# FFN weight low parts by accumulating DMA: source of the accumulate, release of the raw weight ring, chunk order of the down projection

A Trainium2 kernel in raw Bass, reviewed for correctness before it was run.

## The reference

~~~python
import math
import jax
import jax.numpy as jnp
from jax import lax
import numpy as np
D_MODEL = 2048
BATCH = 1
SEQ = 256
DEPTH = 2
N_MIXERS = 2
N_HEADS = 8
HEAD_DIM = 128
V_DIM = 2 * HEAD_DIM
ATTN_WIDTH = N_HEADS * V_DIM
DIFF_QKV_COLS = 2 * N_HEADS * HEAD_DIM * 2 + N_HEADS * V_DIM
SW_GROUPS = ((128, 1), (512, 4), (2048, 16))
N_SW_GROUPS = len(SW_GROUPS)
SW_STEPS = 128
SW_GROUP_COLS = 2 * N_HEADS * HEAD_DIM + N_HEADS * V_DIM
BLOCK = 128
NUM_BUCKETS = 32
MAX_DISTANCE = 2048
D_FF = 5632
CONV_WIDTH = 3
EPS = 1e-6
NEG = -1e30
N_DIFF_LAYERS = (DEPTH + 1) // 2
N_DIL_LAYERS = DEPTH // 2
kernel_name = "hybrid_diffattn_dilated_convffn"
def rmsnorm(x, g):
    xf = x.astype(jnp.float32)
    y = xf * lax.rsqrt(jnp.mean(xf * xf, axis=-1, keepdims=True) + EPS)
    return (y * g.astype(jnp.float32)).astype(x.dtype)
def t5_bucket(dist):
    max_exact = NUM_BUCKETS // 2
    n = jnp.maximum(dist, 0)
    nf = jnp.maximum(n, 1).astype(jnp.float32)
    large = max_exact + (jnp.log(nf / max_exact) / math.log(MAX_DISTANCE / max_exact)
                         * (NUM_BUCKETS - max_exact)).astype(jnp.int32)
    large = jnp.minimum(large, NUM_BUCKETS - 1)
    return jnp.where(n < max_exact, n, large)
def diff_attention(h, w_qkv, q_gain, k_gain, lam, subln_g, w_o, rel_bias, layer_idx):
    B, S, _ = h.shape
    qkv = h @ w_qkv
    nqk = 2 * N_HEADS * HEAD_DIM
    q, k, v = jnp.split(qkv, [nqk, 2 * nqk], axis=-1)
    q = rmsnorm(q.reshape(B, S, N_HEADS, 2, HEAD_DIM), q_gain)
    k = rmsnorm(k.reshape(B, S, N_HEADS, 2, HEAD_DIM), k_gain)
    v = v.reshape(B, S, N_HEADS, V_DIM)
    lam_init = 0.8 - 0.6 * math.exp(-0.3 * layer_idx)
    lf = lam.astype(jnp.float32)
    lam_full = jnp.exp(jnp.sum(lf[0] * lf[1])) - jnp.exp(jnp.sum(lf[2] * lf[3])) + lam_init
    scale = HEAD_DIM ** -0.5
    nq = S // BLOCK
    q_blocks = q.reshape(B, nq, BLOCK, N_HEADS, 2, HEAD_DIM).transpose(1, 0, 2, 3, 4, 5)
    k_pos = jnp.arange(S)
    def block_fn(args):
        qb, start = args
        q_pos = start + jnp.arange(BLOCK)
        dist = q_pos[:, None] - k_pos[None, :]
        bias = jnp.moveaxis(rel_bias[t5_bucket(dist)], -1, 0).astype(jnp.float32)
        logits = jnp.einsum('bqhme,bkhme->bhmqk', qb, k).astype(jnp.float32) * scale + bias[:, None]
        logits = jnp.where(dist >= 0, logits, NEG)
        p = jax.nn.softmax(logits, axis=-1)
        a = p[:, :, 0] - lam_full * p[:, :, 1]
        return jnp.einsum('bhqk,bkhe->bqhe', a.astype(v.dtype), v)
    o = lax.map(block_fn, (q_blocks, jnp.arange(nq, dtype=jnp.int32) * BLOCK))
    o = o.transpose(1, 0, 2, 3, 4).reshape(B, S, N_HEADS, V_DIM)
    o = rmsnorm(o, subln_g) * (1.0 - lam_init)
    return o.reshape(B, S, ATTN_WIDTH) @ w_o
def dilated_attention(h, w_qkv, q_gain, k_gain, w_o, rel_bias):
    B, S, _ = h.shape
    qkv = (h @ w_qkv).reshape(B, S, N_SW_GROUPS, SW_GROUP_COLS)
    nqk = N_HEADS * HEAD_DIM
    scale = HEAD_DIM ** -0.5
    a_idx = jnp.arange(BLOCK)
    b_idx = jnp.arange(2 * BLOCK)
    dist_sub = a_idx[:, None] + BLOCK - b_idx[None, :]
    in_window = (dist_sub >= 0) & (dist_sub <= SW_STEPS)
    outs, lses = [], []
    for g, (window, dil) in enumerate(SW_GROUPS):
        q, k, v = jnp.split(qkv[:, :, g], [nqk, 2 * nqk], axis=-1)
        q = rmsnorm(q.reshape(B, S, N_HEADS, HEAD_DIM), q_gain[g])
        k = rmsnorm(k.reshape(B, S, N_HEADS, HEAD_DIM), k_gain[g])
        v = v.reshape(B, S, N_HEADS, V_DIM)
        L = S // dil
        nb = -(-L // BLOCK)
        Lp = nb * BLOCK
        def to_blocks(t):
            e = t.shape[-1]
            t = t.reshape(B, L, dil, N_HEADS, e)
            t = jnp.pad(t, ((0, 0), (0, Lp - L), (0, 0), (0, 0), (0, 0)))
            return t.reshape(B, nb, BLOCK, dil, N_HEADS, e)
        def with_prev(t):
            prev = jnp.pad(t[:, :-1], ((0, 0), (1, 0), (0, 0), (0, 0), (0, 0), (0, 0)))
            return jnp.concatenate([prev, t], axis=2)
        qb = to_blocks(q)
        kk = with_prev(to_blocks(k))
        vv = with_prev(to_blocks(v))
        bias = jnp.moveaxis(rel_bias[t5_bucket(dist_sub * dil)], -1, 0).astype(jnp.float32)
        key_valid = (jnp.arange(nb)[:, None] * BLOCK - BLOCK + b_idx[None, :]) >= 0
        mask = in_window[None] & key_valid[:, None, :]
        logits = jnp.einsum('bnqrhe,bnkrhe->bnrhqk', qb, kk).astype(jnp.float32) * scale + bias
        logits = jnp.where(mask[None, :, None, None], logits, NEG)
        m = jnp.max(logits, axis=-1, keepdims=True)
        p = jnp.exp(logits - m)
        l = jnp.sum(p, axis=-1, keepdims=True)
        o = jnp.einsum('bnrhqk,bnkrhe->bnqrhe', (p / l).astype(v.dtype), vv)
        lse = (m + jnp.log(l))[..., 0]
        o = o.reshape(B, Lp, dil, N_HEADS, V_DIM)[:, :L].reshape(B, S, N_HEADS, V_DIM)
        lse = lse.transpose(0, 1, 4, 2, 3).reshape(B, Lp, dil, N_HEADS)[:, :L].reshape(B, S, N_HEADS)
        outs.append(o)
        lses.append(lse)
    alpha = jax.nn.softmax(jnp.stack(lses, axis=0), axis=0)
    o = alpha[0][..., None] * outs[0] + alpha[1][..., None] * outs[1] + alpha[2][..., None] * outs[2]
    return o.astype(h.dtype).reshape(B, S, ATTN_WIDTH) @ w_o
def conv_ffn(h, w_up, conv_w, conv_b, w_down):
    u = h @ w_up
    c = u.shape[-1]
    u = lax.conv_general_dilated(u, conv_w[:, None, :].astype(u.dtype), window_strides=(1,),
                                 padding=[(CONV_WIDTH - 1, 0)],
                                 dimension_numbers=('NWC', 'WIO', 'NWC'),
                                 feature_group_count=c) + conv_b
    gate, val = jnp.split(u, 2, axis=-1)
    return (jax.nn.silu(gate) * val) @ w_down
def setup_inputs(seed: int = 0) -> dict:
    key = jax.random.key(seed)
    ks = jax.random.split(key, 20)
    f32 = jnp.float32
    nrm = lambda k, shape, s: jax.random.normal(k, shape, f32) * s
    gain = lambda k, shape: 1.0 + 0.02 * jax.random.normal(k, shape, f32)
    return {
        "x": jax.random.normal(ks[0], (BATCH, SEQ, D_MODEL), f32),
        "rel_bias": nrm(ks[1], (NUM_BUCKETS, N_HEADS), 0.2),
        "ln_mix": gain(ks[2], (DEPTH, D_MODEL)),
        "ln_ffn": gain(ks[3], (DEPTH, D_MODEL)),
        "a_w_qkv": nrm(ks[4], (N_DIFF_LAYERS, D_MODEL, DIFF_QKV_COLS), D_MODEL ** -0.5),
        "a_q_norm": gain(ks[5], (N_DIFF_LAYERS, HEAD_DIM)),
        "a_k_norm": gain(ks[6], (N_DIFF_LAYERS, HEAD_DIM)),
        "a_lambda": nrm(ks[7], (N_DIFF_LAYERS, 4, HEAD_DIM), 0.1),
        "a_subln": gain(ks[8], (N_DIFF_LAYERS, V_DIM)),
        "a_w_o": nrm(ks[9], (N_DIFF_LAYERS, ATTN_WIDTH, D_MODEL), ATTN_WIDTH ** -0.5),
        "b_w_qkv": nrm(ks[10], (N_DIL_LAYERS, D_MODEL, N_SW_GROUPS * SW_GROUP_COLS), D_MODEL ** -0.5),
        "b_q_norm": gain(ks[11], (N_DIL_LAYERS, N_SW_GROUPS, HEAD_DIM)),
        "b_k_norm": gain(ks[12], (N_DIL_LAYERS, N_SW_GROUPS, HEAD_DIM)),
        "b_w_o": nrm(ks[13], (N_DIL_LAYERS, ATTN_WIDTH, D_MODEL), ATTN_WIDTH ** -0.5),
        "f_w_up": nrm(ks[14], (DEPTH, D_MODEL, 2 * D_FF), D_MODEL ** -0.5),
        "f_conv_w": nrm(ks[15], (DEPTH, CONV_WIDTH, 2 * D_FF), CONV_WIDTH ** -0.5),
        "f_conv_b": nrm(ks[16], (DEPTH, 2 * D_FF), 0.02),
        "f_w_down": nrm(ks[17], (DEPTH, D_FF, D_MODEL), D_FF ** -0.5),
    }
def reference(x, rel_bias, ln_mix, ln_ffn, a_w_qkv, a_q_norm, a_k_norm, a_lambda, a_subln, a_w_o,
              b_w_qkv, b_q_norm, b_k_norm, b_w_o, f_w_up, f_conv_w, f_conv_b, f_w_down):
    h = x
    for i in range(DEPTH):
        y = rmsnorm(h, ln_mix[i])
        j = i // N_MIXERS
        if i % N_MIXERS == 0:
            h = h + diff_attention(y, a_w_qkv[j], a_q_norm[j], a_k_norm[j], a_lambda[j],
                                   a_subln[j], a_w_o[j], rel_bias, i)
        else:
            h = h + dilated_attention(y, b_w_qkv[j], b_q_norm[j], b_k_norm[j], b_w_o[j], rel_bias)
        h = h + conv_ffn(rmsnorm(h, ln_ffn[i]), f_w_up[i], f_conv_w[i], f_conv_b[i], f_w_down[i])
    return h
_drawn_inputs = setup_inputs
def setup_inputs(seed=0):
    import zlib
    import numpy as np
    out = dict(_drawn_inputs(seed))
    spreads = {}
    factors = {'ln_ffn': 3.289,
     'a_q_norm': 3.63,
     'a_k_norm': 4.001,
     'a_subln': 3.91,
     'b_q_norm': 23.109,
     'b_k_norm': 25.391,
     'f_conv_b': 3.319}
    for name, (base, spread) in spreads.items():
        noise = np.random.default_rng([zlib.crc32(name.encode()), seed]).standard_normal(out[name].shape)
        drawn = base * np.exp(spread * noise) if base else spread * noise
        out[name] = jnp.asarray(drawn.astype(out[name].dtype))
    for name, factor in factors.items():
        out[name] = (out[name] * factor).astype(out[name].dtype)
    return out
~~~

## The kernel before

This version passed the check below.

Parts that the change does not touch are left out, as marked.

~~~python
import math
from contextlib import ExitStack
import numpy as np
import concourse.bass as bass
from concourse import mybir
F32 = mybir.dt.float32
F32R = mybir.dt.float32r
I32 = mybir.dt.int32
ALU = mybir.AluOpType
ACT = mybir.ActivationFunctionType
AX = mybir.AxisListType
P = 128
SEQ, D = 256, 2048
M = SEQ // P
KB = D // P
H, HD, VD = 8, 128, 256
F = 5632
FB = F // P
EPS = 1e-6
SCALE = HD ** -0.5
BUCKETS, MAX_DISTANCE = 32, 2048
GROUPS = ((128, 1), (512, 4), (2048, 16))
G = len(GROUPS)
MASKED = -1e30
LAM_INIT = 0.8 - 0.6 * math.exp(-0.3 * 0)
W = 2048
SLOTS = 4
LEAD = 2
TWO = (("std", 0), ("std", 1), ("std", 2), ("std", 3), ("one", 4), ("std", 5), ("sum", 4), ("one", 6), ("sum", 6), ("std", 7))
THREE = (("std", 0), ("std", 1), ("std", 2), ("one", 4), ("std", 3), ("sum", 4), ("one", 5), ("sum", 5), ("one", 6), ("sum", 6),
         ("std", 7))
FOUR = (("std", 0), ("std", 1), ("std", 2), ("one", 4), ("one", 5), ("sum", 4), ("sum", 5), ("one", 6), ("one", 7), ("sum", 6),
        ("sum", 7), ("std", 3))
MIXED = (4, 5, 6, 7)
X_MIXED = (3, 3, 4, 3)
UP_BY_DMA = (2,)
DOWN_BY_DMA = ()
PAIRS, HALVES = FB // 2, 2
UP_ENTRIES = [THREE if 0 < t < FB // 4 - 1 else TWO for t in range(FB // 4)]
def down_pass(plain, groups):
    order = [("std", j) for j in range(plain)]
    j = plain
    for size in groups:
        order += [("one", j), ("std", j + 1), ("sum", j)] + [("std", j + i) for i in range(2, size)]
        j += size
    order += [("std", i) for i in range(j, PAIRS)]
    assert sorted(j for what, j in order if what != "sum") == list(range(PAIRS))
    return order
DOWN_ENTRIES = [(what, p, j) for p, form in enumerate(((6, (2, 2, 3, 3, 2, 3)), (3, (3, 2, 2, 3, 3, 2, 3)))) for what, j in down_pass(*form)]
B_ENTRIES = tuple(("all", j) for j in range(4)) + FOUR
MIX_PAIRS, H_MIX = len(MIXED), 2
B_ONES = [e for e, (what, j) in enumerate(B_ENTRIES) if what == "one"]
B_SUMS = [e for e, (what, j) in enumerate(B_ENTRIES) if what == "sum"]
A_ENTRIES = tuple(("all", j) for j in range(4)) + (
    ("std", 0), ("std", 1), ("std", 2), ("one", 4), ("std", 3), ("one", 5), ("sum", 4), ("sum", 5), ("one", 6), ("sum", 6),
    ("std", 7))
OUT_IN_HALVES = tuple(("left", j) for j in range(8)) + tuple(("right", j) for j in range(8))
OUT_IN_QUARTERS = (tuple(("left", j) for j in range(6)) + (("third", 0), ("third", 1), ("third", 2), ("left", 6), ("left", 7), ("third", 3))
                   + tuple(("fourth", i) for i in range(4)))
A_PAIRS = H // 2
A_ONES = [e for e, (what, j) in enumerate(A_ENTRIES) if what == "one"]
A_SUMS = [A_ENTRIES.index(("sum", A_ENTRIES[e][1])) for e in A_ONES]
A_PAIR, B_HEAD, OUT, UP_BLOCKS, DOWN = len(A_ENTRIES), len(B_ENTRIES), 16, FB // 4, len(DOWN_ENTRIES)
UP_FIRST = [sum(len(e) for e in UP_ENTRIES[:t]) for t in range(UP_BLOCKS + 1)]
UP_ALL = [entry for entries in UP_ENTRIES for entry in entries]
# ... lines 66 to 73 left out
END = DN0[1] + DOWN
def up_entry(c):
    for first, end in zip(UP0, DN0):
        if first <= c < end:
            return c - first
    return None
def down_entry(c):
    for first in DN0:
        if first <= c < first + DOWN:
            return c - first
    return None
def kind(c):
# ... lines 86 to 92 left out
    return "std" if e is None else UP_ALL[e][0]
def by_dma(c):
    if up_entry(c) is not None:
        t = max(t for t in range(UP_BLOCKS) if UP_FIRST[t] <= up_entry(c))
# ... lines 97 to 108 left out
def landed(c):
    return 16 * sum(loads_of(i) for i in range(c % SLOTS, c + 1, SLOTS))
def lows(c):
    return sum(not by_dma(i) for i in range(c + 1))
def sums(c):
    return sum(kind(i) == "sum" for i in range(c + 1))
DMA_LOWS = [c for c in range(END) if by_dma(c)]
DOWN_FAST = [e for e, (what, p, j) in enumerate(DOWN_ENTRIES) if what == "one"]
DOWN_LAST_ONE = [max(e for e in DOWN_FAST if DOWN_ENTRIES[e][1] == p) for p in range(HALVES)]
DOWN_END = [max(e for e, entry in enumerate(DOWN_ENTRIES) if entry[1] == p) for p in range(HALVES)]
H_BLOCKS = 2 * UP_BLOCKS
# ... lines 120 to 124 left out
BLOCK_FIRST = [min(e for e in range(DOWN) if h_block(e) == b) for b in range(H_BLOCKS)]
BLOCK_LAST = [max(e for e in range(DOWN) if h_block(e) == b) for b in range(H_BLOCKS)]
SPLIT_AT = [None] * 3 + [5] + [BLOCK_LAST[b - 2] + 4 for b in range(4, H_BLOCKS)]
G_MIX, G_FFN, G_AQ, G_AK, G_BQ, G_BK, G_SUB = 0, 32, 64, 65, 66, 69, 72
GAINS = 74
ROW = 384
A_STEPS = (2, 3, 5, 6, 8)
A_LAST_STEPS = (2, 3, 5, 6, 7)
A_BETWEEN = (True, True, False, False, False)
A_LAST_BETWEEN = (True, True, False, True, False)
B_STEPS = (2, 3, 5, 6)
B_LAST_STEPS = (1, 2, 4, 5)
B_ADD_AT = (4, 6, 7)
B_AHEAD = (0, B_STEPS[0], B_STEPS[1] + 1)
PHASE = 14336
MAGIC = 0x5F3759DF
NEWTON = 3
WARM, KEEP_WARM = 11, 6
# ... lines 143 to 158 left out
class Chain:
    def __init__(self, engine, sem):
        self.engine, self.sem, self.n = engine, sem, 0
    def step(self, instruction):
        instruction.then_inc(self.sem, 1)
        self.n += 1
    def settle(self):
        self.engine.wait_ge(self.sem, self.n)
def trunk(nc, x, rel_bias, ln_mix, ln_ffn, a_w_qkv, a_q_norm, a_k_norm, a_lambda, a_subln, a_w_o,
          b_w_qkv, b_q_norm, b_k_norm, b_w_o, f_w_up, f_conv_w, f_conv_b, f_w_down,
          identity, onehot, masks, out):
    bias_rows = nc.dram_tensor("bias_rows", (H, ROW), F32)
    bias_wide = nc.dram_tensor("bias_wide", (P, H, ROW), F32)
    with ExitStack() as ctx:
        def sb(name, shape, dt=F32):
            return ctx.enter_context(nc.sbuf_tensor(name, shape, dt))
        def sem(name):
            return ctx.enter_context(nc.semaphore(name))
# ... lines 177 to 186 left out
        psum = ctx.enter_context(nc.psum_tensor("psum", [P, 8, 512], F32))
# ... lines 188 to 244 left out
        (
            ident_in, onehot_in, rel_in, lam_in, mix_gain_in, ffn_gain_in, small_gain_in, conv_in
        ) = (sem(n) for n in (
            "ident_in", "onehot_in", "rel_in", "lam_in", "mix_gain_in", "ffn_gain_in", "small_gain_in",
            "conv_in"))
        (
            pe_setup, bias_rows_made, bias_rows_out, bias_wide_out, a_row_in, b_mask_in,
            gains_ready, lam_prod, lam_exp, lam_ready, consts_ready, rel_ones
        ) = (sem(n) for n in (
            "pe_setup", "bias_rows_made", "bias_rows_out", "bias_wide_out", "a_row_in",
            "b_mask_in", "gains_ready", "lam_prod", "lam_exp", "lam_ready", "consts_ready", "rel_ones"))
        w_in = [sem(f"w_in{s}") for s in range(SLOTS)]
        w_piece_in = [sem(f"w_piece_in{i}") for i in range(4)]
        hi_ready, lo_ready, used = sem("w_hi_ready"), sem("w_lo_ready"), sem("w_used")
        sum_ready, lo_negated = sem("w_sum_ready"), sem("w_lo_negated")
        lo_added = [sem(f"w_lo_added{i}") for i in range(2)]
        mix_ready, mix_hi, mix_lo = sem("mix_ready"), sem("mix_hi"), sem("mix_lo")
        p1_out, p6_out, combined, u_summed = sem("p1_out"), sem("p6_out"), sem("combined"), sem("u_summed")
        dve_chain = sem("dve_chain")
        warm_ready, piece_hi, piece_lo = sem("warm_ready"), sem("w_piece_hi"), sem("w_piece_lo")
        r_add, r_sq, r_rstd = (sem(n) for n in ("r_add", "r_sq", "r_rstd"))
        xT_ps, xT_hi, xT_lo = sem("xT_ps"), sem("xT_hi"), sem("xT_lo")
        xs_hi, xs_lo = sem("xs_hi"), sem("xs_lo")
        (a_p1_out, a_p6_out, a_combined, a_summed, a_sq_ready, a_qkn, a_tqk, a_qT_ready, a_kT_ready, a_v_ready,
         a_scores, a_lg_ready, a_nmx_ready, a_probs, a_diff, a_ta, a_aT_ready, a_pv, a_osq_ready, a_o_rstd, a_on, a_to,
         a_oT_act, a_oT_dve) = (sem(n) for n in (
             "a_p1_out", "a_p6_out", "a_combined", "a_summed", "a_sq_ready", "a_qkn", "a_tqk", "a_qT_ready", "a_kT_ready",
             "a_v_ready", "a_scores", "a_lg_ready", "a_nmx_ready", "a_probs", "a_diff", "a_ta", "a_aT_ready",
             "a_pv", "a_osq_ready", "a_o_rstd", "a_on", "a_to", "a_oT_act", "a_oT_dve"))
        (b_raw_act, b_raw_dve, b_sq_ready, b_qkn, b_vheld, b_tqk, b_qT_ready, b_kT_ready, b_scores, b_row_in, b_bias_ready,
         b_lg_ready, b_nmx, b_exp, b_rden, b_probs, b_tp, b_pT_act, b_pT_dve, b_pv, b_oT_act,
# ... lines 276 to 288 left out
        block = ctx.enter_context(nc.Block())
        def at_least(engine, s, value):
            if not (isinstance(value, int) and value <= 0):
                engine.wait_ge(s, value)
        def xT_bank(n, k):
            if n == 0:
# ... lines 295 to 302 left out
        def up_bank(layer, odd, tile=0):
            return 4 * ((odd + layer) % 2) + 2 * tile
        def down_bank(layer, p):
            return 4 * ((1 - layer + p) % 2)
        def mixes_made(layer, f):
            return len(DOWN_FAST) * layer + f + 1
        def out_bank(half):
            return 4 - 4 * half
        def block_of(prev, b):
            return bass.ds(prev * 4 + b, 1)
        def tiles_of(ring, slot):
            return ring[:, slot, :].rearrange("p (i c) -> p i c", i=4)
        def lo_made(engine, c):
            if by_dma(c):
                n = DMA_LOWS.index(c)
                engine.wait_ge(lo_added[n % 2], 16 * (n // 2 + 1))
            else:
                at_least(engine, lo_ready, lows(c))
        def chunk_used(engine, c):
            engine.wait_ge(used, c + 1)
        @block.sync
        def _(sp):
            def load_x(q):
                cols = slice(512 * q, 512 * (q + 1))
                src = x[0].rearrange("(m p) d -> p m d", p=P)[:, :, cols]
                sp.dma_start(resid[:, :, cols], src).then_inc(x_in[q], 16)
            def free_slot(c):
                lo_made(sp, c - SLOTS)
            def load_a_pair(c, p):
                for e, (what, j) in enumerate(A_ENTRIES):
                    if what == "sum":
                        continue
                    first = p == 0 and e < 4
                    if first:
                        if e == 2:
                            sp.wait_ge(w_piece_in[3], 16)
                        if e == 3:
                            sp.wait_ge(w_in[1], landed(c + 1))
                        load_x(e)
                        if e == 2:
                            sp.wait_ge(x_in[1], 16)
                        if e == 3:
                            sp.wait_ge(w_in[2], landed(c + 2))
                    free_slot(c + e)
                    slot = (c + e) % SLOTS
# ... lines 348 to 350 left out
                    if first and e == 0:
                        for i in range(4):
                            sp.dma_start(w_raw[:, slot, 512 * i:512 * (i + 1)],
                                         rows[P * i:P * (i + 1), v_cols]).then_inc(w_piece_in[i], 16)
                    elif what == "all":
                        sp.dma_start(tiles_of(w_raw, slot),
                                     rows[:, v_cols].rearrange("(k p) c -> p k c", p=P)).then_inc(w_in[slot], 16)
                    else:
                        for g, tiles in enumerate((slice(1, 3), slice(0, 4, 3))):
                            for s in range(2):
                                at = 2048 * s + 256 * (2 * p + g)
                                sp.dma_start(tiles_of(w_raw, slot)[:, tiles, 256 * s:256 * (s + 1)],
                                             rows[:, at:at + 256].rearrange("(k p) c -> p k c", p=P)).then_inc(w_in[slot], 16)
            def load_b_head(c, h):
                pieces = ((0, HD, 0), (HD, HD, 1024), (256, VD, 2048))
                for e, (what, j) in enumerate(B_ENTRIES):
# ... lines 367 to 372 left out
                    for at, n, first in pieces:
                        if what == "all":
                            cols = rows[:, :, 4096 * 2 + first:4096 * 2 + first + H * n][:, :, bass.ts(h, n)]
                            sp.dma_start(tiles_of(w_raw, slot)[:, :, at:at + n], cols).then_inc(w_in[slot], 16)
                        else:
                            for g, tiles in enumerate((slice(1, 3), slice(0, 4, 3))):
                                cols = rows[:, :, 4096 * g + first:4096 * g + first + H * n][:, :, bass.ts(h, n)]
                                sp.dma_start(tiles_of(w_raw, slot)[:, tiles, at:at + n], cols).then_inc(w_in[slot], 16)
            def load_out(c, w, entries):
                first = {"left": 0, "right": 1024, "third": 1024, "fourth": 1536}
                for e, (what, j) in enumerate(entries):
                    slot = (c + e) % SLOTS
                    free_slot(c + e)
                    tall, wide = (256, 1024) if what in ("left", "right") else (512, 512)
                    src = w[0, tall * j:tall * (j + 1), first[what]:first[what] + wide].rearrange("(k p) c -> p k c", p=P)
                    dst = w_raw[:, slot, :].rearrange("p (k c) -> p k c", c=wide)
                    sp.dma_start(dst, src).then_inc(w_in[slot], 16)
            def load_up_block(layer, c, t):
                for e, (what, j) in enumerate(UP_ENTRIES[t]):
                    if what == "sum":
                        continue
                    slot = (c + e) % SLOTS
                    free_slot(c + e)
                    rows = f_w_up[layer, 256 * j:256 * (j + 1), :].rearrange("(k p) c -> p k c", p=P)
                    dst = tiles_of(w_raw, slot)
                    sp.dma_start(dst[:, 1:3, :], rows[:, :, 0:F][:, :, bass.ts(t, 512)]).then_inc(w_in[slot], 16)
                    sp.dma_start(dst[:, 0::3, :], rows[:, :, F:2 * F][:, :, bass.ts(t, 512)]).then_inc(w_in[slot], 16)
            def load_ffn(layer):
                c = UP0[layer]
                for t in range(UP_BLOCKS):
                    load_up_block(layer, c + UP_FIRST[t], t)
                c = DN0[layer]
                for e, (what, p, j) in enumerate(DOWN_ENTRIES):
                    if what == "sum":
                        continue
                    slot = (c + e) % SLOTS
                    free_slot(c + e)
                    rows = f_w_down[layer, 256 * j:256 * (j + 1), 1024 * p:1024 * (p + 1)].rearrange(
                        "(k p) c -> p k c", p=P)
                    dst = tiles_of(w_raw, slot)
                    sp.dma_start(dst[:, 1:3, :], rows[:, :, 0:512]).then_inc(w_in[slot], 16)
                    sp.dma_start(dst[:, 0::3, :], rows[:, :, 512:1024]).then_inc(w_in[slot], 16)
            for p in range(A_PAIRS):
                load_a_pair(A0 + p * A_PAIR, p)
            load_out(AO0, a_w_o, OUT_IN_QUARTERS)
            load_ffn(0)
            for h in range(H):
                load_b_head(B0 + h * B_HEAD, h)
            load_out(BO0, b_w_o, OUT_IN_HALVES)
            load_ffn(1)
            for q in range(2):
                sp.wait_ge(r_add, 12 + q + 1)
                sp.dma_start(out[0].rearrange("(m p) d -> p m d", p=P)[:, :, 512 * q:512 * (q + 1)],
                             resid[:, :, 512 * q:512 * (q + 1)]).then_inc(out_done, 16)
            for i in range(2 * M):
                q, m = 2 + i // M, i % M
                sp.wait_ge(out_ready, i + 1)
                sp.dma_start(out[0, P * m:P * (m + 1), 512 * q:512 * (q + 1)],
                             resid[:, m, 512 * q:512 * (q + 1)]).then_inc(out_done, 16)
            sp.wait_ge(out_done, 16 * 6)
        @block.gpsimd
        def _(pool):
            pool.dma_start(t_onehot[0:BUCKETS + 1, :], onehot).then_inc(onehot_in, 16)
            pool.dma_start(t_rel[0:BUCKETS, :], rel_bias).then_inc(rel_in, 16)
            for at, g in ((G_AQ, a_q_norm), (G_AK, a_k_norm), (G_BQ, b_q_norm[0]), (G_BK, b_k_norm[0]),
                          (G_SUB, a_subln.rearrange("l (k e) -> (l k) e", e=P))):
                pool.dma_start(t_gain[at:at + g.shape[0], :], g).then_inc(small_gain_in, 16)
            pool.wait_ge(w_in[2], landed(A0 + 2))
            for layer in range(2):
                pool.dma_start(t_conv[0:2 * FB, 4 * layer:4 * layer + 3, :],
                              f_conv_w[layer].rearrange("t (j e) -> j t e", e=P)).then_inc(conv_in, 16)
                pool.dma_start(t_conv[0:2 * FB, 4 * layer + 3, :],
                              f_conv_b[layer].rearrange("(j e) -> j e", e=P)).then_inc(conv_in, 16)
            pool.dma_start(t_lam, a_lambda.partition_broadcast(P).rearrange("p l a e -> p (l a) e")).then_inc(lam_in, 16)
            def tables(first, heads):
                return bass.AP(bias_wide, first * ROW + P - 1, [[H * ROW - 1, P], [ROW, heads], [1, SEQ]])
            pool.wait_ge(bias_rows_made, 1)
            pool.dma_start(bias_rows[:, :], t_rows[0:H, :]).then_inc(bias_rows_out, 16)
            pool.wait_ge(bias_rows_out, 16)
            pool.dma_start(bias_wide[:, :, :],
                           bass.AP(bias_rows, 0, [[0, P], [ROW, H], [1, ROW]])).then_inc(bias_wide_out, 16)
            pool.wait_ge(bias_wide_out, 16)
            pool.dma_start(a_bias, tables(0, H)).then_inc(a_row_in, 16)
            def add_lows(layer):
                for n, c in enumerate(DMA_LOWS):
                    if UP0[layer] <= c < DN0[layer] + DOWN:
                        pool.wait_ge(lo_negated, n + 1)
                        pool.dma_start(w_lo[:, c % SLOTS, :], w_raw[:, c % SLOTS, :],
                                       accum_op=ALU.add).then_inc(lo_added[n % 2], 16)
            pool.wait_ge(a_row_in, 16)
            add_lows(0)
            pool.wait_ge(r_add, 8)
            pool.dma_start(b_mask, masks).then_inc(b_mask_in, 16)
            pool.wait_ge(b_mask_in, 16)
            def b_head(h):
                if h > 0:
                    pool.wait_ge(b_bias_ready, h)
                pool.dma_start(b_row, tables(h, 1)).then_inc(b_row_in, 16)
                pool.wait_ge(b_row_in, 16 * h + 16)
                if h > 0:
                    pool.wait_ge(b_lg_ready, h)
                nc.gpsimd.tensor_tensor(b_bias, b_row.unsqueeze(1).to_broadcast([P, G, SEQ]), b_mask,
                                        ALU.add).then_inc(b_bias_ready, 1)
            for h in range(H):
# ... lines 477 to 479 left out
        def _(act):
            def split(c):
                if c >= END:
                    return
                slot = c % SLOTS
                act.wait_ge(w_in[slot], landed(c))
                at_least(act, used, c - SLOTS + 1)
                nc.scalar.activation(w_hi[:, slot, :], w_raw[:, slot, :], ACT.Copy).then_inc(hi_ready, 1)
            def split_up(c):
                slot = c % SLOTS
                if kind(c) == "sum":
                    act.wait_ge(sum_ready, sums(c))
                else:
                    act.wait_ge(w_in[slot], landed(c))
                act.wait_ge(used, c - SLOTS + 1)
                cols = slice(512 if kind(c) == "one" else 0, W)
                nc.scalar.activation(w_hi[:, slot, cols], w_raw[:, slot, cols], ACT.Copy).then_inc(hi_ready, 1)
                if by_dma(c):
                    nc.scalar.activation(w_lo[:, slot, :], w_raw[:, slot, :], ACT.Copy, scale=-1.0).then_inc(lo_negated, 1)
            def split_b(c):
                slot = c % SLOTS
                if kind(c) == "sum":
                    act.wait_ge(sum_ready, sums(c))
                else:
                    act.wait_ge(w_in[slot], landed(c))
                act.wait_ge(used, c - SLOTS + 1)
                cols = slice(512 if kind(c) == "one" else 0, W)
                nc.scalar.activation(w_hi[:, slot, cols], w_raw[:, slot, cols], ACT.Copy).then_inc(hi_ready, 1)
            def split_piece(c, i):
                if c == A0:
                    act.wait_ge(w_piece_in[i], 16)
                else:
                    act.wait_ge(w_in[c], landed(c))
                cols = slice(512 * i, 512 * (i + 1))
                ins = nc.scalar.activation(w_hi[:, c, cols], w_raw[:, c, cols], ACT.Copy)
                ins.then_inc(hi_ready if i == 3 else piece_hi, 1)
            def squares(n, q):
                for m in range(M):
# ... lines 518 to 547 left out
            def a_take_p1(c, p, odd):
                chunk_used(act, c)
                at_least(act, a_tqk, p)
                at_least(act, a_diff, p)
                nc.scalar.activation(a_raw[:, 0, :], psum[:, a_bank(1 - odd), :], ACT.Copy).then_inc(a_p1_out, 1)
            def a_squares(p):
                at_least(act, a_scores, p)
# ... lines 555 to 571 left out
            def a_take_aT(p, base):
                act.wait_ge(a_ta, p + 1)
                at_least(act, a_pv, p)
                nc.scalar.activation(a_aT.rearrange("p (h a) b -> p h (a b)", h=2), psum[:, base + 2:base + 4, 0:3 * P],
                                     ACT.Copy).then_inc(a_aT_ready, 1)
            def a_square_o(p, base):
                act.wait_ge(a_pv, p + 1)
# ... lines 579 to 591 left out
            def a_take_oT(p, base):
                act.wait_ge(a_to, p + 1)
                nc.scalar.activation(a_oT[:, 4 * p:4 * p + 4:2, :], psum[:, base + 2, :].rearrange("p (a b) -> p a b", a=2),
                                     ACT.Copy, scale=sub_g[:, 0:1]).then_inc(a_oT_act, 1)
            def a_attend(j, p, steps, base):
                if j == 0:
# ... lines 598 to 642 left out
            def split_o(oT, oT_act, oT_dve, hd, group):
                act.wait_ge(oT_act, hd // group + 1)
                act.wait_ge(oT_dve, hd // group + 1)
                nc.scalar.activation(xT[:, 2 * hd:2 * hd + 2, 0, :], oT[:, 2 * hd:2 * hd + 2, :],
                                     ACT.Copy).then_inc(xs_hi, 1)
            def a_out_proj(c):
                chunk_used(act, c - 1)
# ... lines 650 to 686 left out
            def take_p1(c, layer, odd, tg):
                chunk_used(act, c)
                nc.scalar.activation(u[:, 0, :], psum[:, up_bank(layer, 1 - odd), :], ACT.Copy).then_inc(p1_out, 1)
            def scale_u(layer, tg):
                for i in range(2 * M):
# ... lines 692 to 695 left out
            def mix_high(n):
                act.wait_ge(mix_ready, n + 1)
                pairs = slice(0, X_MIXED[n])
                nc.scalar.activation(mixT[:, :, pairs, 0, :], mix_f32[:, :, pairs, :], ACT.Copy).then_inc(mix_hi, 1)
            def conv_init(layer, odd, tile, t, tg):
                act.wait_ge((gate_t, val_t)[tile], tg + 1)
# ... lines 702 to 749 left out
            def split_h(layer, b):
                slot, k = h_slot(b), 4 * (b % UP_BLOCKS)
                nc.scalar.activation(xT[:, slot:slot + 4, 0, :], hT[:, k:k + 4, :], ACT.Copy).then_inc(xs_hi, 1)
            def h_mix_high(layer, f):
                if f >= MIX_PAIRS:
                    chunk_used(act, DN0[layer] + DOWN_FAST[f - MIX_PAIRS] + 2)
                act.wait_ge(h_mixed, mixes_made(layer, f))
                nc.scalar.activation(mixT[:, :, f % MIX_PAIRS, 0, :], h_mix[:, f % H_MIX, :, :], ACT.Copy).then_inc(h_mix_hi, 1)
            def down_take_p1(layer, p):
                chunk_used(act, DN0[layer] + DOWN_LAST_ONE[p])
                nc.scalar.activation(u[:, 0, :], psum[:, down_bank(layer, 1 - p), :], ACT.Copy).then_inc(down_p1, 1)
            def down(layer, c, n):
                last = UP_BLOCKS * (layer + 1) - 1
# ... lines 763 to 790 left out
            def b_take(c, h, odd):
# ... lines 792 to 794 left out
                if is_turn(h, 0):
                    act.wait_ge(r_rstd, 3)
                nc.scalar.activation(b_raw[:, 4, :], psum[:, b_bank(odd), :], ACT.Copy).then_inc(b_raw_act, 1)
            def b_take_p1(c, h, odd):
                chunk_used(act, c)
                at_least(act, b_tp, h)
                nc.scalar.activation(b_raw[:, 0, :], psum[:, b_bank(1 - odd), :], ACT.Copy).then_inc(b_p1_out, 1)
            def b_squares(h):
                act.wait_ge(b_raw_act, h + 1)
# ... lines 804 to 814 left out
            def b_attend(j, h, steps, base=0):
# ... lines 816 to 835 left out
                if j == steps[2]:
                    act.wait_ge(b_tp, h + 1)
                    at_least(act, b_pv, h)
                    nc.scalar.activation(b_pT[:, 0:4, :], psum[:, base, :].rearrange("p (a b) -> p a b", a=4),
                                         ACT.Copy).then_inc(b_pT_act, 1)
                if j == steps[3]:
                    act.wait_ge(b_pv, h + 1)
                    nc.scalar.activation(b_oT[:, bass.ds(2 * h, 1), :],
                                         psum[:, base + 3, 0:SEQ].rearrange("p (a b) -> p a b", a=1),
                                         ACT.Copy).then_inc(b_oT_act, 1)
            def split_ahead(c, e, end):
                ahead = c + e + LEAD + 1
# ... lines 848 to 894 left out
        def _(dve):
            chain = Chain(dve, dve_chain)
            def split(c):
                if c >= END:
                    return
                slot = c % SLOTS
                dve.wait_ge(hi_ready, c + 1)
                nc.vector.tensor_tensor(w_lo[:, slot, :], w_raw[:, slot, :], w_hi[:, slot, :],
                                        ALU.subtract).then_inc(lo_ready, 1)
            def split_up(c):
                if by_dma(c):
                    return
                slot = c % SLOTS
                dve.wait_ge(hi_ready, c + 1)
                cols = slice(512 if kind(c) == "one" else 0, W)
                nc.vector.tensor_tensor(w_lo[:, slot, cols], w_raw[:, slot, cols], w_hi[:, slot, cols],
                                        ALU.subtract).then_inc(lo_ready, 1)
            def split_b(c):
                slot = c % SLOTS
                dve.wait_ge(hi_ready, c + 1)
                cols = slice(512 if kind(c) == "one" else 0, W)
                nc.vector.tensor_tensor(w_lo[:, slot, cols], w_raw[:, slot, cols], w_hi[:, slot, cols],
                                        ALU.subtract).then_inc(lo_ready, 1)
            def b_add_weights(c, to):
                dve.wait_ge(w_in[c % SLOTS], landed(c))
                lo_made(dve, to - SLOTS)
                sum_tiles(c, to)
            def add_weights(c, to):
                dve.wait_ge(w_in[c % SLOTS], landed(c))
                lo_made(dve, to - SLOTS)
                sum_tiles(c, to)
            def sum_tiles(c, to):
                b, t = tiles_of(w_raw, c % SLOTS), tiles_of(w_raw, to % SLOTS)
                chain.step(nc.vector.tensor_tensor(t[:, 0:2, :], b[:, 1::2, :], b[:, 0:1, :].to_broadcast([P, 2, 512]),
                                                   ALU.add))
                chain.settle()
                chain.step(nc.vector.tensor_tensor(t[:, 2, :], t[:, 0, :], b[:, 3, :], ALU.add))
                chain.settle()
                nc.vector.tensor_tensor(t[:, 3, :], t[:, 2, :], b[:, 2, :], ALU.add).then_inc(sum_ready, 1)
            def mix_x(n):
                dve.wait_ge(xT_hi, KB * n + 2 * MIXED[X_MIXED[n] - 1] + 2)
                pairs = slice(0, X_MIXED[n])
                x = x_f32[:, 0:2 * X_MIXED[n], :].rearrange("p (i k) c -> p i k c", k=2)
                a11, a12, a21, a22 = (x[:, :, k, P * m:P * (m + 1)] for m in range(M) for k in range(2))
                s1, s2, s3, s4 = (mix_f32[:, i, pairs, :] for i in range(4))
# ... lines 940 to 960 left out
            def sum_u(c, layer, odd, tg):
                chunk_used(dve, c)
                dve.wait_ge(combined, tg + 1)
                for i in range(2 * M):
                    nc.vector.tensor_tensor(u[:, i, :], psum[:, up_bank(layer, odd) + i, :], u[:, i, :],
                                            ALU.add).then_inc(u_summed, 1)
            def rsqrt(dst, src, tmp, means, ready):
                chain.settle()
                for i, (cols, mean) in enumerate(means):
# ... lines 970 to 994 left out
            def split_piece(c, i):
                if i == 3:
                    dve.wait_ge(hi_ready, c + 1)
                else:
                    dve.wait_ge(piece_hi, 3 * c + i + 1)
                cols = slice(512 * i, 512 * (i + 1))
                ins = nc.vector.tensor_tensor(w_lo[:, c, cols], w_raw[:, c, cols], w_hi[:, c, cols], ALU.subtract)
                ins.then_inc(lo_ready if i == 3 else piece_lo, 1)
            def take_xT(n, gain, q, part=range(4)):
                for k in (4 * q + i for i in part):
# ... lines 1005 to 1049 left out
            def a_take_k(p, base):
                dve.wait_ge(a_tqk, p + 1)
                nc.vector.tensor_scalar(a_kT.rearrange("p (h i) b -> p h (i b)", h=2), psum[:, base + 2:base + 4, :],
                                        gains[:, G_AK:G_AK + 1], None, ALU.mult).then_inc(a_kT_ready, 1)
            def a_softmax(p, base):
                dve.wait_ge(a_scores, p + 1)
# ... lines 1056 to 1074 left out
                chain.settle()
                nc.vector.tensor_scalar(a_nmx, a_mx, -1.0, None, ALU.mult).then_inc(a_nmx_ready, 1)
            def a_subtract(p):
                dve.wait_ge(a_probs, p + 1)
# ... lines 1079 to 1092 left out
            def a_take_oT(p, base):
                dve.wait_ge(a_to, p + 1)
                nc.vector.tensor_scalar(a_oT[:, 4 * p + 1:4 * p + 4:2, :],
                                        psum[:, base + 3, :].rearrange("p (a b) -> p a b", a=2),
                                        sub_g[:, 1:2], None, ALU.mult).then_inc(a_oT_dve, 1)
            def a_attend(j, p, steps, base):
                if j == 0:
# ... lines 1100 to 1293 left out
            def mix_h(layer, f):
                what, p, j = DOWN_ENTRIES[DOWN_FAST[f]]
                a11, a12, a21, a22 = (hT[:, 2 * j + k, P * m:P * (m + 1)] for m in range(M) for k in range(2))
                s1, s2, s3, s4 = (h_mix[:, f % H_MIX, i, :] for i in range(4))
                dve.wait_ge(h_ready, UP_BLOCKS * (layer + 1))
                if f >= H_MIX:
                    dve.wait_ge(h_mix_lo, mixes_made(layer, f - H_MIX))
# ... lines 1301 to 1420 left out
            def b_attend(j, h, steps, base=0):
# ... lines 1422 to 1431 left out
                if j == steps[1]:
# ... lines 1433 to 1447 left out
                    chain.settle()
                    nc.vector.tensor_scalar(nmx[:, 0:2], mx[:, 0:2], -1.0, None, ALU.mult).then_inc(b_nmx, 1)
                if j == steps[1] + 1:
                    dve.wait_ge(b_exp, h + 1)
# ... lines 1452 to 1541 left out
        def _(pe):
# ... lines 1543 to 1563 left out
            def first_chunk(c):
                for i in range(4):
                    k = 4 * c + i
                    if i == 3:
                        pe.wait_ge(lo_ready, c + 1)
                    else:
                        pe.wait_ge(piece_lo, 3 * c + i + 1)
# ... lines 1571 to 1579 left out
                ins.then_inc(used, 1)
            def moving(c, blocks, n, outs, first, last, between=None):
                slot = c % SLOTS
                pe.wait_ge(hi_ready, c + 1)
                for i, k in enumerate(blocks):
                    for t, banks in enumerate(outs):
# ... lines 1586 to 1591 left out
                if between is not None:
                    between()
                pe.wait_ge(lo_ready, lows(c))
                for i, k in enumerate(blocks):
                    for t, banks in enumerate(outs):
# ... lines 1597 to 1644 left out
            def a_entry_of(c, e, p, odd):
# ... lines 1646 to 1653 left out
                def high_made():
                    pe.wait_ge(hi_ready, c + 1)
                def low_made():
                    lo_made(pe, c)
# ... lines 1658 to 1737 left out
            SQUARE = ((0, 0, 1), (0, 1, 2), (1, 0, 0), (1, 1, 3))
            def plain_square(c, x, own, start, stop, high_made, low_made, upper_free=None):
                high_made()
                for half, i, tile in SQUARE:
# ... lines 1742 to 1758 left out
            def last_square(c, x, own):
                for half, tiles in enumerate(((1, 2), (0, 3))):
                    for m in range(M):
                        for i, tile in enumerate(tiles):
                            ins = product(x[i], m, c, tile, psum[:, own + 2 * half + m, :], False, i == 1)
                        ins.then_inc(last_part, 1)
            def fast_one(c, x, mix, own, other, start, stop, high_made, low_made, first_free=None):
                high_made()
                high(x[1], 0, c, 2, psum[:, own, :])
# ... lines 1768 to 2022 left out
INPUTS = ["x", "rel_bias", "ln_mix", "ln_ffn", "a_w_qkv", "a_q_norm", "a_k_norm", "a_lambda", "a_subln", "a_w_o",
          "b_w_qkv", "b_q_norm", "b_k_norm", "b_w_o", "f_w_up", "f_conv_w", "f_conv_b", "f_w_down"]
def kernel(**inputs):
# ... lines 2026 to 2030 left out
    given = {n: nc.dram_tensor(f"in_{n}", a.shape, mybir.dt.from_np(a.dtype), kind="ExternalInput").ap()
             for n, a in arrays.items()}
    out = nc.dram_tensor("out", (1, SEQ, D), F32, kind="ExternalOutput").ap()
# ... lines 2034 to 2037 left out
~~~

## The change

The low part of some weight chunks is formed by the DMA engines: ScalarE writes the negated high part to `w_lo`, and a GpSimd-queue DMA adds the full-precision weights. The change takes those weights straight from DRAM, so a `w_raw` slot can be reloaded once ScalarE has read it, without waiting for the accumulate. Three early chunks of each layer's down projection join the scheme to relieve VectorE. The first down pass is regrouped to start its pair-mixing one entry earlier, with seven mixed groups instead of six.

~~~diff
--- before.py
+++ after.py
@@ -33,9 +33,9 @@
         ("sum", 7), ("std", 3))
 MIXED = (4, 5, 6, 7)
 X_MIXED = (3, 3, 4, 3)
 UP_BY_DMA = (2,)
-DOWN_BY_DMA = ()
+DOWN_BY_DMA = (2, 3, 4)
 PAIRS, HALVES = FB // 2, 2
 UP_ENTRIES = [THREE if 0 < t < FB // 4 - 1 else TWO for t in range(FB // 4)]
 def down_pass(plain, groups):
     order = [("std", j) for j in range(plain)]
@@ -45,9 +45,9 @@
         j += size
     order += [("std", i) for i in range(j, PAIRS)]
     assert sorted(j for what, j in order if what != "sum") == list(range(PAIRS))
     return order
-DOWN_ENTRIES = [(what, p, j) for p, form in enumerate(((6, (2, 2, 3, 3, 2, 3)), (3, (3, 2, 2, 3, 3, 2, 3)))) for what, j in down_pass(*form)]
+DOWN_ENTRIES = [(what, p, j) for p, form in enumerate(((5, (2, 2, 3, 2, 3, 2, 3)), (3, (3, 2, 2, 3, 3, 2, 3)))) for what, j in down_pass(*form)]
 B_ENTRIES = tuple(("all", j) for j in range(4)) + FOUR
 MIX_PAIRS, H_MIX = len(MIXED), 2
 B_ONES = [e for e, (what, j) in enumerate(B_ENTRIES) if what == "one"]
 B_SUMS = [e for e, (what, j) in enumerate(B_ENTRIES) if what == "sum"]
@@ -256,9 +256,9 @@
         w_in = [sem(f"w_in{s}") for s in range(SLOTS)]
         w_piece_in = [sem(f"w_piece_in{i}") for i in range(4)]
         hi_ready, lo_ready, used = sem("w_hi_ready"), sem("w_lo_ready"), sem("w_used")
         sum_ready, lo_negated = sem("w_sum_ready"), sem("w_lo_negated")
-        lo_added = [sem(f"w_lo_added{i}") for i in range(2)]
+        lo_added = [sem(f"w_lo_added{i}") for i in range(3)]
         mix_ready, mix_hi, mix_lo = sem("mix_ready"), sem("mix_hi"), sem("mix_lo")
         p1_out, p6_out, combined, u_summed = sem("p1_out"), sem("p6_out"), sem("combined"), sem("u_summed")
         dve_chain = sem("dve_chain")
         warm_ready, piece_hi, piece_lo = sem("warm_ready"), sem("w_piece_hi"), sem("w_piece_lo")
@@ -314,11 +314,22 @@
             return ring[:, slot, :].rearrange("p (i c) -> p i c", i=4)
         def lo_made(engine, c):
             if by_dma(c):
                 n = DMA_LOWS.index(c)
-                engine.wait_ge(lo_added[n % 2], 16 * (n // 2 + 1))
+                engine.wait_ge(lo_added[n % 3], 32 * (n // 3 + 1))
             else:
                 at_least(engine, lo_ready, lows(c))
+        def raw_read(engine, c):
+            if by_dma(c):
+                engine.wait_ge(hi_ready, c + 1)
+            else:
+                at_least(engine, lo_ready, lows(c))
+        def weights_up(layer, t, j):
+            rows = f_w_up[layer, 256 * j:256 * (j + 1), :].rearrange("(k p) c -> p k c", p=P)
+            return [rows[:, :, at:at + F][:, :, bass.ts(t, 512)] for at in (0, F)]
+        def weights_down(layer, p, j):
+            rows = f_w_down[layer, 256 * j:256 * (j + 1), 1024 * p:1024 * (p + 1)].rearrange("(k p) c -> p k c", p=P)
+            return [rows[:, :, at:at + 512] for at in (0, 512)]
         def chunk_used(engine, c):
             engine.wait_ge(used, c + 1)
         @block.sync
         def _(sp):
@@ -326,9 +337,9 @@
                 cols = slice(512 * q, 512 * (q + 1))
                 src = x[0].rearrange("(m p) d -> p m d", p=P)[:, :, cols]
                 sp.dma_start(resid[:, :, cols], src).then_inc(x_in[q], 16)
             def free_slot(c):
-                lo_made(sp, c - SLOTS)
+                raw_read(sp, c - SLOTS)
             def load_a_pair(c, p):
                 for e, (what, j) in enumerate(A_ENTRIES):
                     if what == "sum":
                         continue
@@ -392,12 +403,11 @@
                     if what == "sum":
                         continue
                     slot = (c + e) % SLOTS
                     free_slot(c + e)
-                    rows = f_w_up[layer, 256 * j:256 * (j + 1), :].rearrange("(k p) c -> p k c", p=P)
                     dst = tiles_of(w_raw, slot)
-                    sp.dma_start(dst[:, 1:3, :], rows[:, :, 0:F][:, :, bass.ts(t, 512)]).then_inc(w_in[slot], 16)
-                    sp.dma_start(dst[:, 0::3, :], rows[:, :, F:2 * F][:, :, bass.ts(t, 512)]).then_inc(w_in[slot], 16)
+                    for tiles, cols in zip((slice(1, 3), slice(0, 4, 3)), weights_up(layer, t, j)):
+                        sp.dma_start(dst[:, tiles, :], cols).then_inc(w_in[slot], 16)
             def load_ffn(layer):
                 c = UP0[layer]
                 for t in range(UP_BLOCKS):
                     load_up_block(layer, c + UP_FIRST[t], t)
@@ -406,13 +416,11 @@
                     if what == "sum":
                         continue
                     slot = (c + e) % SLOTS
                     free_slot(c + e)
-                    rows = f_w_down[layer, 256 * j:256 * (j + 1), 1024 * p:1024 * (p + 1)].rearrange(
-                        "(k p) c -> p k c", p=P)
                     dst = tiles_of(w_raw, slot)
-                    sp.dma_start(dst[:, 1:3, :], rows[:, :, 0:512]).then_inc(w_in[slot], 16)
-                    sp.dma_start(dst[:, 0::3, :], rows[:, :, 512:1024]).then_inc(w_in[slot], 16)
+                    for tiles, cols in zip((slice(1, 3), slice(0, 4, 3)), weights_down(layer, p, j)):
+                        sp.dma_start(dst[:, tiles, :], cols).then_inc(w_in[slot], 16)
             for p in range(A_PAIRS):
                 load_a_pair(A0 + p * A_PAIR, p)
             load_out(AO0, a_w_o, OUT_IN_QUARTERS)
             load_ffn(0)
@@ -455,11 +463,17 @@
             pool.dma_start(a_bias, tables(0, H)).then_inc(a_row_in, 16)
             def add_lows(layer):
                 for n, c in enumerate(DMA_LOWS):
                     if UP0[layer] <= c < DN0[layer] + DOWN:
+                        if up_entry(c) is not None:
+                            t = max(t for t in range(UP_BLOCKS) if UP_FIRST[t] <= up_entry(c))
+                            weights = weights_up(layer, t, UP_ENTRIES[t][up_entry(c) - UP_FIRST[t]][1])
+                        else:
+                            weights = weights_down(layer, *DOWN_ENTRIES[down_entry(c)][1:])
                         pool.wait_ge(lo_negated, n + 1)
-                        pool.dma_start(w_lo[:, c % SLOTS, :], w_raw[:, c % SLOTS, :],
-                                       accum_op=ALU.add).then_inc(lo_added[n % 2], 16)
+                        for tiles, cols in zip((slice(1, 3), slice(0, 4, 3)), weights):
+                            pool.dma_start(tiles_of(w_lo, c % SLOTS)[:, tiles, :], cols,
+                                           accum_op=ALU.add).then_inc(lo_added[n % 3], 16)
             pool.wait_ge(a_row_in, 16)
             add_lows(0)
             pool.wait_ge(r_add, 8)
             pool.dma_start(b_mask, masks).then_inc(b_mask_in, 16)
@@ -492,11 +506,11 @@
                 else:
                     act.wait_ge(w_in[slot], landed(c))
                 act.wait_ge(used, c - SLOTS + 1)
                 cols = slice(512 if kind(c) == "one" else 0, W)
-                nc.scalar.activation(w_hi[:, slot, cols], w_raw[:, slot, cols], ACT.Copy).then_inc(hi_ready, 1)
                 if by_dma(c):
                     nc.scalar.activation(w_lo[:, slot, :], w_raw[:, slot, :], ACT.Copy, scale=-1.0).then_inc(lo_negated, 1)
+                nc.scalar.activation(w_hi[:, slot, cols], w_raw[:, slot, cols], ACT.Copy).then_inc(hi_ready, 1)
             def split_b(c):
                 slot = c % SLOTS
                 if kind(c) == "sum":
                     act.wait_ge(sum_ready, sums(c))
@@ -916,13 +930,13 @@
                 nc.vector.tensor_tensor(w_lo[:, slot, cols], w_raw[:, slot, cols], w_hi[:, slot, cols],
                                         ALU.subtract).then_inc(lo_ready, 1)
             def b_add_weights(c, to):
                 dve.wait_ge(w_in[c % SLOTS], landed(c))
-                lo_made(dve, to - SLOTS)
+                raw_read(dve, to - SLOTS)
                 sum_tiles(c, to)
             def add_weights(c, to):
                 dve.wait_ge(w_in[c % SLOTS], landed(c))
-                lo_made(dve, to - SLOTS)
+                raw_read(dve, to - SLOTS)
                 sum_tiles(c, to)
             def sum_tiles(c, to):
                 b, t = tiles_of(w_raw, c % SLOTS), tiles_of(w_raw, to % SLOTS)
                 chain.step(nc.vector.tensor_tensor(t[:, 0:2, :], b[:, 1::2, :], b[:, 0:1, :].to_broadcast([P, 2, 512]),
~~~

## The check

The check is the build for the chip, then a run in the instruction-level simulator with its race detector on. The run must end, and the outputs must be finite and agree with the reference within bounds. The ways it can end:

A. it passes
B. a data race: two accesses to the same memory (SBUF, PSUM or DRAM) that nothing orders, a PSUM bank conflict among them
C. a semaphore race: a wait that different increments can meet, or an increment or clear that is not ordered with a wait and can change what the wait sees
D. deadlock or hang: instructions wait on each other for ever, whether the build finds the cycle, the simulator stops, or the run times out
E. NaN or inf turns up in an output or on the way
F. wrong values: finite, but they differ from the reference by more than the check allows
G. a read of memory that was never written or still holds another tile's data, or an access out of bounds
H. the build refuses the kernel: no space, an operand or instruction that the hardware rules do not allow, or a check of the builder such as low-precision accumulation
I. the chip stops the program with an error

## The review, before the run

**`w_raw` release.** The accumulate no longer reads `w_raw`, so for a DMA chunk the readers are the two ACT activations. `raw_read` waits `hi_ready >= c + 1`, and `hi_ready` now sits on the second activation, after the negation. SP's reload therefore follows both reads, given in-order completion on ACT. The old version relied on the same property with the order reversed: SP waited on the chain behind the negation, which covered the earlier high copy. Other chunks still wait `lo_ready >= lows(c)`. The sum at down entry 7 writes the slot of entry 3, a DMA chunk. `raw_read(dve, to - SLOTS)` covers it, and ACT's step for entry 3 needs nothing later from VectorE.

**`w_in`.** SP increments a slot's semaphore for c+4 only after `hi_ready` of c, and ACT passed `landed(c)` before that. Ordered.

**`w_lo`.** ACT negates after `used >= c - SLOTS + 1`. Pool waits `lo_negated >= n + 1`, then adds into two disjoint tile sets, `slice(1, 3)` and `slice(0, 4, 3)`. PE waits in `lo_made`. The next writer of the slot is ordered through `used`. The Trainium skill's DMA page warns that nothing holds the bytes of an accumulate's destination; here nothing else touches those bytes while it is in flight.

**`lo_added`.** Two DMAs of 16 give 32 per chunk, and the wait is `32 * (n // 3 + 1)` on `n % 3`. Chunks n and n+3 share a semaphore. Down entries 2, 3 and 4 are consecutive in `DMA_LOWS`, so they get three different semaphores. Their partners are up-block or next-layer chunks, well over four chunks away. The negation of n+3 therefore follows `used` of n, hence PE's wait. Only PE is seen waiting here now.

**DRAM source.** `weights_up` and `weights_down` are the slices SP loads. Shapes are [128, 2, 512] on both sides, with the same tile placement. The weights are never written. The f32-to-f32r accumulate stays on the GpSimd queue, as the skill's DMA page requires for cast and accumulate.

**Regrouping.** 5 + (2+2+3+2+3+2+3) = 22 pairs, so the assert holds. Pass 0 has 29 entries, `DOWN` goes from 57 to 58, and there are 14 "one" entries. Entries 2–4 are all "std", assuming `DOWN_BY_DMA` indexes entries.

**Split points.** More groups now straddle h blocks. `BLOCK_LAST` for blocks 2, 3 and 4 is 7, 10 and 13, so `SPLIT_AT` for blocks 4, 5 and 6 is 11, 14 and 17, against first uses at 9, 12 and 15. That looks late. However, the +4 matches the `used >= c - SLOTS + 1` wait of ACT's split, so such a step needs only entry `BLOCK_LAST[b-2]`. Every first use comes after that: 9 > 7, 12 > 10, 15 > 13, 23 > 20, 26 > 24, 29 > 27, 31 > 28. The old order already had a lateness of two (block 8: 22 against 20), so this is no new kind of stall.

**Pass change.** The last "one" of pass 0 is entry 25, its sum is 27 and the pass ends at 28. The gap from last "one" to pass end shrinks from 4 to 3. ACT must take the shared product before its step 33, which waits for entry 29, and entry 25 is done long before that. Pass 1's first "one" stays four entries after pass 0's end.

**Least trust.** The first "one" moves from entry 6 to 5. `mix_h` waits for all h blocks (`h_ready`), including the last up block, whose convolution seems to be interleaved with early down steps in code not shown. A step number fixed for the old order could make an engine wait on its own later work. The hidden PE down path must also use `lo_made`; the helper is used even for phase A, and `DOWN_BY_DMA` already existed, which suggests it does.

**Numerics.** The low part is the same sum as before. One extra mixed group adds little error.

Chances: A 72, B 7, C 3, D 11, E 1, F 3, G 1, H 2, I 0.

Forecast: A

## The result

The version passed the check. It also gave the right result on a Trainium2 chip.

## An earlier try

An earlier version of this change failed with a semaphore race:

~~~text
SemaphoreRace: Pool (I-1752) increments semaphore 138:w_lo_added1 from 160 to 176 and is not ordered after PE (I-14338)'s wait for it >= 160, which can be met by Pool (I-1746) (incremented it to 144), Pool (I-1747) (incremented it to 160) and also by Pool (I-1747) (incremented it to 160) and this update: on hardware the wait may pass after either.
~~~

From that version to this one:

~~~diff
--- before.py
+++ after.py
@@ -40,19 +40,19 @@
 def down_pass(plain, groups):
     order = [("std", j) for j in range(plain)]
     j = plain
     for size in groups:
         order += [("one", j), ("std", j + 1), ("sum", j)] + [("std", j + i) for i in range(2, size)]
         j += size
     order += [("std", i) for i in range(j, PAIRS)]
     assert sorted(j for what, j in order if what != "sum") == list(range(PAIRS))
     return order
-DOWN_ENTRIES = [(what, p, j) for p, form in enumerate(((5, (2, 2, 3, 3, 2, 3, 2)), (3, (3, 2, 2, 3, 3, 2, 3)))) for what, j in down_pass(*form)]
+DOWN_ENTRIES = [(what, p, j) for p, form in enumerate(((5, (2, 2, 3, 2, 3, 2, 3)), (3, (3, 2, 2, 3, 3, 2, 3)))) for what, j in down_pass(*form)]
 B_ENTRIES = tuple(("all", j) for j in range(4)) + FOUR
 MIX_PAIRS, H_MIX = len(MIXED), 2
 B_ONES = [e for e, (what, j) in enumerate(B_ENTRIES) if what == "one"]
 B_SUMS = [e for e, (what, j) in enumerate(B_ENTRIES) if what == "sum"]
 A_ENTRIES = tuple(("all", j) for j in range(4)) + (
     ("std", 0), ("std", 1), ("std", 2), ("one", 4), ("std", 3), ("one", 5), ("sum", 4), ("sum", 5), ("one", 6), ("sum", 6),
     ("std", 7))
 OUT_IN_HALVES = tuple(("left", j) for j in range(8)) + tuple(("right", j) for j in range(8))
 OUT_IN_QUARTERS = (tuple(("left", j) for j in range(6)) + (("third", 0), ("third", 1), ("third", 2), ("left", 6), ("left", 7), ("third", 3))
@@ -251,19 +251,19 @@
             pe_setup, bias_rows_made, bias_rows_out, bias_wide_out, a_row_in, b_mask_in,
             gains_ready, lam_prod, lam_exp, lam_ready, consts_ready, rel_ones
         ) = (sem(n) for n in (
             "pe_setup", "bias_rows_made", "bias_rows_out", "bias_wide_out", "a_row_in",
             "b_mask_in", "gains_ready", "lam_prod", "lam_exp", "lam_ready", "consts_ready", "rel_ones"))
         w_in = [sem(f"w_in{s}") for s in range(SLOTS)]
         w_piece_in = [sem(f"w_piece_in{i}") for i in range(4)]
         hi_ready, lo_ready, used = sem("w_hi_ready"), sem("w_lo_ready"), sem("w_used")
         sum_ready, lo_negated = sem("w_sum_ready"), sem("w_lo_negated")
-        lo_added = [sem(f"w_lo_added{i}") for i in range(2)]
+        lo_added = [sem(f"w_lo_added{i}") for i in range(3)]
         mix_ready, mix_hi, mix_lo = sem("mix_ready"), sem("mix_hi"), sem("mix_lo")
         p1_out, p6_out, combined, u_summed = sem("p1_out"), sem("p6_out"), sem("combined"), sem("u_summed")
         dve_chain = sem("dve_chain")
         warm_ready, piece_hi, piece_lo = sem("warm_ready"), sem("w_piece_hi"), sem("w_piece_lo")
         r_add, r_sq, r_rstd = (sem(n) for n in ("r_add", "r_sq", "r_rstd"))
         xT_ps, xT_hi, xT_lo = sem("xT_ps"), sem("xT_hi"), sem("xT_lo")
         xs_hi, xs_lo = sem("xs_hi"), sem("xs_lo")
         (a_p1_out, a_p6_out, a_combined, a_summed, a_sq_ready, a_qkn, a_tqk, a_qT_ready, a_kT_ready, a_v_ready,
          a_scores, a_lg_ready, a_nmx_ready, a_probs, a_diff, a_ta, a_aT_ready, a_pv, a_osq_ready, a_o_rstd, a_on, a_to,
@@ -309,19 +309,19 @@
         def out_bank(half):
             return 4 - 4 * half
         def block_of(prev, b):
             return bass.ds(prev * 4 + b, 1)
         def tiles_of(ring, slot):
             return ring[:, slot, :].rearrange("p (i c) -> p i c", i=4)
         def lo_made(engine, c):
             if by_dma(c):
                 n = DMA_LOWS.index(c)
-                engine.wait_ge(lo_added[n % 2], 32 * (n // 2 + 1))
+                engine.wait_ge(lo_added[n % 3], 32 * (n // 3 + 1))
             else:
                 at_least(engine, lo_ready, lows(c))
         def raw_read(engine, c):
             if by_dma(c):
                 engine.wait_ge(hi_ready, c + 1)
             else:
                 at_least(engine, lo_ready, lows(c))
         def weights_up(layer, t, j):
             rows = f_w_up[layer, 256 * j:256 * (j + 1), :].rearrange("(k p) c -> p k c", p=P)
@@ -466,19 +466,19 @@
                     if UP0[layer] <= c < DN0[layer] + DOWN:
                         if up_entry(c) is not None:
                             t = max(t for t in range(UP_BLOCKS) if UP_FIRST[t] <= up_entry(c))
                             weights = weights_up(layer, t, UP_ENTRIES[t][up_entry(c) - UP_FIRST[t]][1])
                         else:
                             weights = weights_down(layer, *DOWN_ENTRIES[down_entry(c)][1:])
                         pool.wait_ge(lo_negated, n + 1)
                         for tiles, cols in zip((slice(1, 3), slice(0, 4, 3)), weights):
                             pool.dma_start(tiles_of(w_lo, c % SLOTS)[:, tiles, :], cols,
-                                           accum_op=ALU.add).then_inc(lo_added[n % 2], 16)
+                                           accum_op=ALU.add).then_inc(lo_added[n % 3], 16)
             pool.wait_ge(a_row_in, 16)
             add_lows(0)
             pool.wait_ge(r_add, 8)
             pool.dma_start(b_mask, masks).then_inc(b_mask_in, 16)
             pool.wait_ge(b_mask_in, 16)
             def b_head(h):
                 if h > 0:
                     pool.wait_ge(b_bias_ready, h)
                 pool.dma_start(b_row, tables(h, 1)).then_inc(b_row_in, 16)
~~~

## Which parts matter

Each of these was run through the same check:

- the change without its part at lines 396 to 414 (from `rows = f_w_up[layer, 256 * j:256 * (j + 1), :].rearrange("(k p) c -> p`) of the kernel before: passed the check
- the change without its part at lines 459 to 499 (from `pool.wait_ge(lo_negated, n + 1)`) of the kernel before: failed with a data race ("RaceCondition: Single-core race (core 0) / WRITE(w_raw) without proper synchronization with prior op READ(w_raw) which is Activation instruction #276, but this WRITE is only synchronized with Activation instructions through #275. The current op is SDMA packets on HWDGE queue of SP (qSPDynamicHW) engines 0,1,2,3,4,5,6,7,8,9,10,11,12,13,14,15 (#193 on engine 0). / Prior Instruction I-2397 : ACT Activation out=[dt.float32r@w_lo_set:[[8192, 128], [1, 2048]]] in=[dt.float32@w_raw_set:[[8192, 128], [1, 2048]], 0, -1, 0] func=ActivationFunctionType.Copy  update")

## Why

**Releasing a `w_raw` slot.** SP now reloads a DMA chunk's slot after `raw_read`, which waits `hi_ready >= c + 1`. Two things make that early release sound. The accumulate no longer reads `w_raw`, because its source is `weights_up` or `weights_down` in DRAM. And in `split_up` the copy that raises `hi_ready` comes after the negation, so the wait covers both of ScalarE's reads.

The run with lines 459 to 499 restored shows what the order is worth. There the high copy came first, and the detector refused a WRITE of `w_raw` by SP's queue. It named Activation #276, whose output is `w_lo_set`, as the unordered reader, with synchronization only "through #275". The output and its place just after the covered instruction identify it as the negation. That run also restored the accumulate out of `w_raw`, which nothing in SP's `hi_ready` wait would have ordered, and the single increment of 16 on `lo_added[n % 2]`, which does not match the new waits in `lo_made`. The report names neither, so both are read from the code only (not run on their own).

**The sum that lands on a DMA chunk's slot.** With five plain pairs, entries 0 to 4 are "std", and the first group is "one" at 5, "std" at 6 and "sum" at 7. The sum at entry 7 overwrites the slot of entry 3. `raw_read(dve, to - SLOTS)` holds it until ScalarE has read that slot twice, provided the hidden `by_dma` lines take `DOWN_BY_DMA` as entry numbers.

**`lo_added` counts.** Each chunk posts two DMAs of 16, hence `32 * (n // 3 + 1)`. The earlier try had two semaphores and failed. Its wait for 160 on `w_lo_added1` means 32 × 5, so `n // 2` is 4 and n is 9. The increment from 160 to 176 is the first DMA of n = 11. That DMA's own wait is for the negation of its chunk, and the one wait on PE that `split_up` puts before the negation is for the use of the chunk four back. Chunks n and n + 2 that lie two entries apart are too close: PE's wait for 160 was not ordered before the step to 176.

The passing version puts n = 9, 10 and 11 on semaphores 0, 1 and 2, each waited for at 128. If n = 9 to 11 are down entries 2 to 4, their partners n − 3 and n + 3 fall in up blocks of about ten chunks each, or in the other layer. There `used >= c - SLOTS + 1` puts PE's wait before the next increment.

**`w_lo`.** Pool adds only after `lo_negated >= n + 1`. The two tile sets `slice(1, 3)` and `slice(0, 4, 3)` cover all four tiles once. PE reads after 32 more counts. The next writer of the slot is ordered through `used`: ScalarE waits on it in `split_up`, and VectorE's subtraction waits on ScalarE's `hi_ready`.

**Values.** `weights_up` and `weights_down` give the slices that SP loads. The run that kept the old loading code in `load_up_block` and `load_ffn` also passed, so that part is only a rewrite.

**Not settled.** The regrouping also changed between the earlier try and this version. The race report concerns only the semaphore, so no run shows whether the earlier grouping would have passed with three semaphores. The interleaving of the down steps lies in omitted lines; the pass shows that it holds, not why.

## On a chip

This version also gave the right result on a Trainium2 chip, so no difference between simulator and chip is shown. One run still samples only some timings: the skill's DMA page says that nothing holds an accumulate's destination between its read and its later write. The exclusive use of `w_lo` therefore rests on the code's waits (`lo_negated`, `lo_added`, `used`).

## The review in hindsight

The forecast was right. The deciding step was the semaphore count: "Down entries 2, 3 and 4 are consecutive in `DMA_LOWS`, so they get three different semaphores." It then ordered n + 3 after PE's wait for n through `used`. The earlier try, with two semaphores, failed on this count.

The other step that mattered was noticing that `hi_ready` "now sits on the second activation, after the negation". The run with the old order raced there. The review noted the order as safe but did not say that the swap is required by the new `raw_read`; the run shows it is.

The place it trusted least, the start of the mixed pairs against the omitted down steps, turned out to hold.

## What to carry to other kernels

When consecutive chunks take turns on a few semaphores, find how far the producer can run ahead of the consumer's wait, and keep two chunks that share a semaphore further apart than that. Two semaphores failed here in a ring of four slots; three passed with what appears to be a run of three consecutive DMA chunks, and a longer run would again put two chunks of one semaphore inside the ring. When a release wait moves to an earlier signal, list every remaining reader of the buffer, on every engine and DMA queue, and check that each is covered; among the readers on one engine, check that the signal does not sit before the last.
